# A change to a kernel

A Trainium2 kernel in raw Bass. Each change is traced through the code before it is run; then its result is given, and at the end why.

## The inputs

From the reference program:

~~~python
D_MODEL = 1024
BATCH = 1
SEQ = 2048
DEPTH = 1
MEM_LEN = 256
SB_HEADS = 4
SB_HEAD_DIM = 128
SB_WIDTH = SB_HEADS * SB_HEAD_DIM
Q_BLOCK = 128
POOL_WINDOWS = (2, 4, 8, 16)
POOL_GROUPS = 4
POOL_GROUP_DIM = 128
POOL_WIDTH = POOL_GROUPS * POOL_GROUP_DIM
LRU_BLOCKS = 8
LRU_BLOCK_DIM = 64
LRU_WIDTH = LRU_BLOCKS * LRU_BLOCK_DIM
CONV_WIDTH = 4
LRU_C = 8.0
XA_HEADS = 4
XA_HEAD_DIM = 128
XA_WIDTH = XA_HEADS * XA_HEAD_DIM
N_BRANCH = 4
BRANCH_WIDTH = 512
DN_ALPHA = (2 * DEPTH) ** 0.25
DN_BETA = (8 * DEPTH) ** -0.25
LN_EPS = 1e-5
SPLIT_SIZES = (SB_WIDTH, SB_WIDTH, SB_WIDTH, SB_WIDTH, POOL_WIDTH, POOL_WIDTH, LRU_WIDTH, LRU_WIDTH, XA_WIDTH, XA_WIDTH, N_BRANCH * D_MODEL)
IN_WIDTH = 10 * 512 + N_BRANCH * D_MODEL
kernel_name = 'hybrid_stickbreak_pool_rglru_memxattn'
_drawn_inputs = setup_inputs
def setup_inputs(seed: int = 0) -> dict:
    key = jax.random.key(seed)
    ks = jax.random.split(key, 20)
    f32 = jnp.float32
    nrm = lambda k, shape, fan_in, mult=1.0: jax.random.normal(k, shape, f32) * (fan_in ** -0.5) * mult
    x = jax.random.normal(ks[0], (BATCH, SEQ, D_MODEL), f32)
    mem = jax.random.normal(ks[1], (BATCH, MEM_LEN, D_MODEL), f32)
    w_in = nrm(ks[2], (DEPTH, D_MODEL, IN_WIDTH), D_MODEL)
    w_pool = nrm(ks[3], (DEPTH, POOL_GROUPS, POOL_GROUP_DIM, POOL_GROUP_DIM), POOL_GROUP_DIM)
    pool_scale = 1.0 + 0.02 * jax.random.normal(ks[4], (DEPTH, POOL_WIDTH), f32)
    conv_w = nrm(ks[5], (DEPTH, CONV_WIDTH, LRU_WIDTH), CONV_WIDTH)
    conv_b = 0.01 * jax.random.normal(ks[6], (DEPTH, LRU_WIDTH), f32)
    w_rg = nrm(ks[7], (DEPTH, LRU_BLOCKS, LRU_BLOCK_DIM, LRU_BLOCK_DIM), LRU_BLOCK_DIM)
    b_rg = 0.01 * jax.random.normal(ks[8], (DEPTH, LRU_WIDTH), f32)
    w_ig = nrm(ks[9], (DEPTH, LRU_BLOCKS, LRU_BLOCK_DIM, LRU_BLOCK_DIM), LRU_BLOCK_DIM)
    b_ig = 0.01 * jax.random.normal(ks[10], (DEPTH, LRU_WIDTH), f32)
    a_c = jax.random.uniform(ks[11], (DEPTH, LRU_WIDTH), f32, minval=0.9, maxval=0.999)
    sig = a_c ** (1.0 / LRU_C)
    lru_L = jnp.log(sig) - jnp.log1p(-sig)
    w_mem_kv = nrm(ks[12], (DEPTH, D_MODEL, 2 * XA_WIDTH), D_MODEL)
    w_branch = nrm(ks[13], (DEPTH, N_BRANCH, BRANCH_WIDTH, D_MODEL), BRANCH_WIDTH, DN_BETA)
    w_out = nrm(ks[14], (DEPTH, D_MODEL, D_MODEL), D_MODEL, DN_BETA)
    ln_g = 1.0 + 0.02 * jax.random.normal(ks[15], (DEPTH, D_MODEL), f32)
    ln_b = 0.02 * jax.random.normal(ks[16], (DEPTH, D_MODEL), f32)
    return {'x': x, 'mem': mem, 'w_in': w_in, 'w_pool': w_pool, 'pool_scale': pool_scale,
            'conv_w': conv_w, 'conv_b': conv_b, 'w_rg': w_rg, 'b_rg': b_rg, 'w_ig': w_ig, 'b_ig': b_ig,
            'lru_L': lru_L, 'w_mem_kv': w_mem_kv, 'w_branch': w_branch, 'w_out': w_out,
            'ln_g': ln_g, 'ln_b': ln_b}
def setup_inputs(seed=0):
    import zlib
    import numpy as np
    out = dict(_drawn_inputs(seed))
    spreads = {}
    factors = {'mem': 6.048,
     'pool_scale': 200.0,
     'conv_b': 200.0,
     'b_rg': 200.0,
     'b_ig': 200.0,
     'w_mem_kv': 5.701,
     'ln_g': 23.431,
     'ln_b': 23.421,
     'conv_w': 25.984,
     'w_rg': 64.0,
     'w_ig': 37.592,
     'lru_L': 44.536}
    for name, (base, spread) in spreads.items():
        noise = np.random.default_rng([zlib.crc32(name.encode()), seed]).standard_normal(out[name].shape)
        drawn = base * np.exp(spread * noise) if base else spread * noise
        out[name] = __import__('jax').numpy.asarray(drawn.astype(out[name].dtype))
    for name, factor in factors.items():
        out[name] = (out[name] * factor).astype(out[name].dtype)
    return out
~~~

## The kernel

This version passes the check below. Parts that the changes do not touch are left out, as marked.

~~~python
from contextlib import ExitStack
import concourse.bass as bass
from concourse import mybir
F32 = mybir.dt.float32
F32R = mybir.dt.float32r
ALU = mybir.AluOpType
ACT = mybir.ActivationFunctionType
AX_X = mybir.AxisListType.X
P = 128
SEQ = 2048
D = 1024
MEM = 256
HALVES = 2
T = SEQ // HALVES
C = 512
NC = T // C
KD = D // P
HEADS = 4
KB = HEADS
NB = 4
FT = D // P
TB = T // P
# ... lines 23 to 34 left out
SQUARE = 32
GROUPS = P // SQUARE
# ... lines 37 to 42 left out
PAIRS = 36
# ... lines 44 to 53 left out
LO_ORDER = ((0, 1, 2, 3, 4, 6, 5, 7, 10, 8, 9, 11, 12, 13), (4, 5, 0, 1, 2, 3, 6, 7, 8, 9, 10, 11, 12, 13))
BLOCKS = C // P
# ... lines 56 to 62 stand in the diff
def wait_if(engine, semaphore, count):
    if count > 0:
        engine.wait_ge(semaphore, count)
def steps_of(half):
    out = []
    for c in range(NC):
        own = half * NC + c
        for k in range(own, -1, -1):
            for j in range(BLOCKS):
                out.append((c, k, j, C - P * (j + 1) if k == own else 0, k == own, k == 0))
    return out
STEPS = [steps_of(h) for h in range(HALVES)]
NS = [len(s) for s in STEPS]
ENDS = [[max(i for i, step in enumerate(s) if step[0] == c) for c in range(NC)] for s in STEPS]
# ... lines 77 to 82 stand in the diff
    return (half * HEADS + h) * ND + sum(step[4] for step in STEPS[half][:s + 1])
def filling(half, h):
# ... lines 85 to 90 left out
def with_values(s):
    return s >= TAIL + 2 and s % BLOCKS in (0, BLOCKS - 1)
def share_of(half, h, s):
    if half and h + 1 == HEADS and 0 < s < 5:
        return 8
    return 1 + (s % BLOCKS == 0) if with_values(s) else 6 if half and s >= NS[half] else 4 if half else 2
def halves_filled(half, h, s):
    n = 2 * len(filling(half, h))
    whole = sum(share_of(half, h, t) for t in range(NS[half] + TAIL))
    part = sum(share_of(half, h, t) for t in range(min(s + 1, NS[half] + TAIL)))
# ... lines 101 to 106 left out
    for name, first, n in (("head", 0, 0), ("merge", M0, 0), ("pool", POOL0, 1), ("merge", M1, 1), ("lru", LRU0, 2),
                           ("merge", M2, 2), ("xa", XA0, 3), ("merge", M3, 3)):
# ... lines 109 to 111 left out
def build(nc, xt, xrow, memt, w8, w4, wgate, wpool, prm, cst, ln_g, ln_b, out):
    with ExitStack() as ctx:
        base = (nc.sbuf_base + 31) // 32 * 32
        KIB = 1024
        def at(name, kib, shape, dt=F32):
            return nc.alloc_sbuf_tensor_at(name, [P] + shape, dt, offset=base + int(kib * KIB))
        def sem(name):
            return ctx.enter_context(nc.semaphore(name))
        XBH = [at(f"XBH{b}", 8 * PLACE[b], [2, C], F32R) for b in range(NU)]
        XBL = [at(f"XBL{b}", 8 * PLACE[b] + 4, [2, C], F32R) for b in range(NU)]
# ... lines 122 to 125 left out
        SR = at("SR", 138, [2 * KD, P])
        R = 148
# ... lines 128 to 134 stand in the diff
        IDENT = at("IDENT", RC + 1, [P])
        NEVER = at("NEVER", RC + 1.5, [P])
        COUNT = at("COUNT", RC + 2, [len(WINDOWS), HALO])
        PRM = at("PRM", RC + 2.25, [KB, P_ALL])
# ... lines 139 to 144 left out
        ST = [at(f"ST{i}", R + 4 * i, [T]) for i in range(3)]
        STL = [at(f"STL{i}", R + 4 * i, [T], F32R) for i in range(3)]
        KHT = [at(f"KHT{i}", R + 12 + 4 * i, [T], F32R) for i in range(2)]
        QH = at("QH", R + 20, [T], F32R)
# ... lines 149 to 160 stand in the diff
        PS = [at(f"PS{i}", R + 32 + 4.0625 * i, [HALO + T]) for i in range(2)]
        PLH = at("PLH", R + 40.125, [T], F32R)
        PLL = at("PLL", R + 44.125, [T], F32R)
        PU = at("PU", R + 48.25, [HALO + T])
        PG = [at(f"PG{i}", R + 52.3125 + 4 * i, [T]) for i in range(2)]
        WPR = at("WPR", R, [HEADS, P])
        WPH = at("WPH", R + 2, [HEADS, P], F32R)
        WPL = at("WPL", R + 28, [HEADS, P], F32R)
        LI_ = [at(f"LI{i}", R + k, [T]) for i, k in enumerate((0, 4, 44.03125))]
        LR_ = [at(f"LR{i}", R + k, [T]) for i, k in enumerate((28, 8, 52.0625))]
        LI, LR = [LI_[i] for i in (0, 1, 0, 2)], [LR_[i] for i in (0, 1, 0, 2)]
# ... lines 172 to 178 stand in the diff
        PTH = [at(f"PTH{c}", R + k, [MEM // P, C], F32R) for c, k in enumerate((44, 60.25))]
        PTL = [at(f"PTL{c}", R + k, [MEM // P, C], F32R) for c, k in enumerate((0, 64.25))]
        XQL = at("XQL", R + 48, [T], F32R)
# ... lines 182 to 184 left out
        PB_LAST = [at(f"PBL{c}", R + k, [C // P * MEM]) for c, k in enumerate((32, 52))]
        KM = [at(f"KM{i}", R + 68.25 + i, [MEM], F32R) for i in range(2)]
        VM = [at(f"VM{i}", R + k, [MEM // P, P], F32R) for i, k in enumerate((70.25, 28))]
        WO = [[at(f"WO{i}H", 32 * i, [KD, C], F32R), at(f"WO{i}L", 32 * i + 16, [KD, C], F32R)] for i in range(2)]
        MERGED = at("MERGED", 64, [FT, T])
        MH = [at(f"MH{i}", 96 + 4 * i, [KD, P], F32R) for i in range(2)]
        ML = [at(f"ML{i}", 104 + 4 * i, [KD, P], F32R) for i in range(2)]
        LNG = at("LNG", R + 28, [D])
        LNB = at("LNB", R + 16, [D])
        RES = [at(f"RES{i}", R + k, [D]) for i, k in enumerate((20, 64.25, 24))]
        OR = [at(f"OR{i}", k, [KD, P]) for i, k in enumerate((112, 116, 120, 134, 124, 138, 128, 142))]
# ... lines 196 to 198 left out
        MW = at("MW", 32, [MEM_TILES, KD, P])
        MRAW = at("MRAW", R + 8, [KD, MEM])
        KMA = [at(f"KMA{i}", R + 24 + 4 * i, [HEADS, MEM], F32R) for i in range(2)]
# ... lines 202 to 208 stand in the diff
        km_keep = nc.dram_tensor("km_keep", (2, P, HEADS * MEM), F32).ap()
        vm_keep = nc.dram_tensor("vm_keep", (2, P, HEADS * MEM), F32).ap()
# ... lines 211 to 213 left out
        ZZ, JX, AO = bank("ZZ", 2), bank("JX"), bank("AO", 2)
        Z0, Z1, ACC, OB = ZZ[:, 0:C], ZZ[:, C:2 * C], AO[:, 0:C], AO[:, C:2 * C]
        ZB, TB_ = [Z0, Z1], [JX, ACC]
        BR = [[Z0, Z1], [ACC, OB]]
        KBANK = [ACC, OB, JX, J[2]]
        ROWS = J + [JX, Z0, Z1, ACC, OB]
        LAST_ROWS = [ROWS[7], ROWS[0]]
# ... lines 221 to 226 left out
        m_in, mw_first = [sem(f"m_in{i}") for i in range(4)], sem("mw_first")
        mv_first, mv_second = sem("mv_first"), sem("mv_second")
# ... lines 229 to 239 stand in the diff
        sig, sil, y_f, y_hi, y_lo = sem("sig"), sem("sil"), sem("y_f"), sem("y_hi"), sem("y_lo")
        b_raw, b_hi, b_lo = [sem(f"b_raw{i}") for i in range(2)], sem("b_hi"), sem("b_lo")
# ... lines 242 to 247 left out
        r_in, i_in, l_in = sem("r_in"), sem("i_in"), sem("l_in")
# ... lines 249 to 259 left out
        o_out = [sem(f"o_out{i}") for i in range(3)]
# ... lines 261 to 266 left out
        def y_count(half, n, h=KB):
            return half * NB * KB * NC + (n * KB + h) * NC
        def f_count(half, n, f=FT):
            return (half * NB + n) * FT + f
        def add_count(half, n, f=FT):
# ... lines 272 to 300 left out
        def places(half, of):
            return of[half], of[half + 1], of[(half + 2) % 3]
# ... lines 303 to 316 left out
        def _(sp):
# ... lines 318 to 332 left out
            def keep_queries(g):
                hh = g // PAIRS * HEADS + g % PAIRS // 2
                sp.wait_ge(ad_done, 4 * g + 2)
                sp.dma_start(pk_q[hh // HEADS, hh % HEADS], places(hh // HEADS, ST)[0][:]).then_inc(q_kept, 16)
            def keep_keys(g):
                half, h = g // PAIRS, g % PAIRS // 2
                hh = half * HEADS + h
                for part, of in enumerate((KHT[h % 2], places(half, STL)[1])):
                    sp.wait_ge(k_lo, hh + 1)
                    sp.dma_start(pk_k[h, :, half * NC:(half + 1) * NC, part, :],
                                 of[:].bitcast(F32).rearrange("p (c n) -> p c n", n=C)).then_inc(k_kept, 16)
# ... lines 344 to 353 stand in the diff
                    sp.wait_ge(k_kept, 32 * (half * HEADS + h + 1))
                wait_if(sp, z_done, BLOCKS * (n - 1))
                sp.dma_start(KC[n % 2][:].bitcast(F32), pk_k[h, :, k ^ 1]).then_inc(k_in[n % 2], 16)
# ... lines 357 to 370 stand in the diff
                head = l < 2 * HEADS
                if i == 1 and l + 1 < PAIRS and g != PAIRS:
# ... lines 373 to 381 left out
            def pair(g, after={}, first=0):
                for i in range(first, PIECES):
# ... lines 384 to 386 left out
            def attention(half, h):
                ns, fill = NS[half], beside(half, h)
                for g, i in fill[:filled(half, h, -1)]:
                    piece(g, i)
                for s in range(ns + TAIL + 1):
                    if s == ns + 1 and h + 1 == HEADS:
# ... lines 393 to 397 left out
                    if s == 1 and h in (1, 2):
                        sp.wait_ge(y_f, y_count(half, 0, h))
# ... lines 400 to 407 stand in the diff
                        load_k(half, h + 1, s - ns)
                    if s:
# ... lines 410 to 437 left out
            def order_gates(half, h):
# ... lines 439 to 447 left out
                first, second = Y[HEADS - 1][:], XC[(h + 1) % 2][:]
# ... lines 449 to 468 left out
            def move_blocks(half, h):
# ... lines 470 to 473 left out
                for c in range(NC):
                    sp.wait_ge(pb_kept[c], 16 * (hh + 1))
                    rows = pk_t[c].rearrange("(i r) (g x) -> g r i x", i=GROUPS, g=GROUPS)
                    for g in range(GROUPS):
                        to = PR[c][SQUARE * g:SQUARE * (g + 1)].rearrange("p t m -> p (t m)")
# ... lines 479 to 627 left out
        def _(pe):
            def pass3(to, w, x, first):
                (wh, wl), (xh, xl) = w, x
                nc.tensor.matmul(to, wh, xh, start=first, stop=True, skip_group_check=True)
                nc.tensor.matmul(to, wh, xl, start=False, stop=True, skip_group_check=True)
                return nc.tensor.matmul(to, wl, xh, start=False, stop=True, skip_group_check=True)
# ... lines 634 to 638 left out
            ONE, SUMMED, TWO = (WH1, WL1), (WHS, WLS), (WH2, WL2)
            def piece(g, i, ks=(0, 1)):
# ... lines 641 to 669 left out
                to, w, w0 = ((a, ONE, 0), (c, SUMMED, 0), (d, ONE, 4), (a, SUMMED, 4), (c, SUMMED, 8), (a, SUMMED, 12),
                             (d, TWO, 0))[i // 2]
                mm = block_product(to, w, w0 + i % 2 * 2, i, i in (0, 2, 4, 12), ks)
# ... lines 673 to 681 left out
            for h in range(HEADS):
                pe.wait_ge(big_raw[h] if h else mw_first, 16)
                for k in range(KD):
# ... lines 685 to 688 left out
                    mm = nc.tensor.matmul(KBANK[h][:, 0:MEM], MW[:, h, k, :], MRAW[:, k, :], start=k == 0,
                                          stop=k == KD - 1)
                mm.then_inc(mk_done, 1)
            def memory_all_values(m, ks):
                to = BR[0][m][:].rearrange("p (h d) -> p h d", h=HEADS)
                for k in ks:
                    if m == 0 and k in (0, KD // 2):
                        pe.wait_ge(mv_second if k else mv_first, 16 * HEADS)
                    mm = nc.tensor.matmul(to, MRAW[:, k, m * P:(m + 1) * P], MW[:, HEADS:, k, :], start=k == 0,
                                          stop=k == KD - 1)
                if ks.stop == KD:
                    mm.then_inc(mv_done, 1)
            def scores(half, h, s):
                gs = first_step(half, h) + s
                c, k, j, a, diag, end = STEPS[half][s]
                n = gs // BLOCKS
# ... lines 705 to 711 left out
                wait_if(pe, scan_done, gs - 1)
                q = slice(c * C + j * P, c * C + (j + 1) * P)
                pass3(ZB[gs % 2][:, 0:C - a], (QH[:, q], QL[:, q]), (KC[n % 2][:, 0, a:C], KC[n % 2][:, 1, a:C]), True
                      ).then_inc(z_done, 1)
            def turned(half, h, s):
                gs = first_step(half, h) + s
# ... lines 718 to 726 stand in the diff
                n, gp = first_group(half, h) + i // 2, 2 * first_group(half, h) + i
                c, k, j, a, diag, end = STEPS[half][2 * i]
# ... lines 729 to 739 stand in the diff
                ns, fill = NS[half], filling(half, h)
                for g, i in fill[:filled(half, h, -1)]:
                    piece(g, i)
                for s in range(ns + TAIL + 1):
                    if s < ns:
                        scores(half, h, s)
                    first = with_values(s) and s < ns + TAIL and s % BLOCKS != 0
                    if first:
                        values(half, h, 2 * ((s - TAIL - 2) // BLOCKS))
                    for k in range(halves_filled(half, h, s - 1), halves_filled(half, h, s)):
                        piece(*fill[k // 2], (k % 2,))
                    if with_values(s) and s < ns + TAIL and not first:
                        values(half, h, 2 * ((s - TAIL - 2) // BLOCKS) + 1)
                    if 0 <= s - TURN < ns:
                        turned(half, h, s - TURN)
            def branch(half, n, i):
                for p in range(2):
# ... lines 757 to 759 left out
                    for k in range(KB):
                        if f == 0:
                            pe.wait_ge(y_lo, (half * NB + n) * KB + k + 1)
                        for m, (w, y) in enumerate(((BH, YH), (BH, YL), (BL, YH))):
                            for c in range(NC):
                                mm = nc.tensor.matmul(BR[p][c][:], w[p][:, k, :], y[k][:, c * C:(c + 1) * C],
                                                      start=(k == 0 and m == 0), stop=(k == KB - 1 and m == 2))
                    mm.then_inc(branch_done, 1)
# ... lines 768 to 775 left out
            def mixing(half, h):
# ... lines 777 to 780 left out
                for c in range(NC):
                    s = slice(c * C, (c + 1) * C)
                    mm = pass3([Z0, Z1][c][:], (WPH[:, h, :], WPL[:, h, :]), (PLH[:, s], PLL[:, s]), True)
                mm.then_inc(mix_done, 1)
            def gates(half, h):
# ... lines 786 to 791 left out
                for c in range(NC):
                    for b in range(2):
                        rows = slice(b * P // 2, (b + 1) * P // 2)
                        mm = nc.tensor.matmul(BR[b][c][:], WGR[rows, :], XC[h % 2][rows, c * C:(c + 1) * C], start=True,
# ... lines 796 to 798 left out
            def memory_scores(half, h):
# ... lines 800 to 805 left out
                for c in range(NC):
                    for t in range(C // P):
                        q = slice(c * C + t * P, c * C + (t + 1) * P)
                        to = BR[c][t // 2][:, (t % 2) * MEM:(t % 2 + 1) * MEM]
                        mm = pass3(to, (XQH[:, q], XQL[:, q]), (KM[0][:], KM[1][:]), True)
# ... lines 811 to 822 left out
            for half in range(HALVES):
# ... lines 824 to 845 left out
                def part_of(t, part, ks):
                    to = ROWS[(2 * t + part) % 8]
                    for k in ks:
                        mm = pass3(to[:], (MH[t % 2][:, k, :], ML[t % 2][:, k, :]), (WO[part][0][:, k, :],
# ... lines 850 to 874 left out
                def last_quarter(e):
                    s, (hi, lo) = slice(e * QUARTER, (e + 1) * QUARTER), WO[1]
                    for k in range(KD):
                        mm = pass3(LAST_ROWS[e][:, 0:QUARTER], (MH[(TB - 1) % 2][:, k, :], ML[(TB - 1) % 2][:, k, :]),
# ... lines 879 to 892 left out
        def _(act):
# ... lines 894 to 897 left out
            def first_tile(g):
# ... lines 899 to 902 left out
                nc.scalar.copy(WH1[:], RAW[0][:]).then_inc(w_hi, 1)
            def sums_of(g, second):
# ... lines 905 to 907 left out
                nc.scalar.copy(WHS[:, k, :], SR[:, k, :]).then_inc(w_hi, 1)
            def second_tile(g):
                act.wait_ge(w_raw[1], 16 * (g + 1))
                wait_if(act, pr_done, PRODUCTS * g)
                nc.scalar.copy(WH2[:], RAW[1][:, 4:8, :]).then_inc(w_hi, 1)
# ... lines 913 to 917 left out
            def room(g, p):
                kind, n, i = stage_of(g)
                half = g // PAIRS
                if kind == "head":
                    hh = half * HEADS + i // 2
# ... lines 923 to 935 stand in the diff
                    if i == 0:
                        if half and not p:
                            act.wait_ge(q_kept, 16 * HEADS * (half + 1))
# ... lines 939 to 951 stand in the diff
                elif kind == "merge":
                    gates_read(half, n - 1, 2 * i + p + 4)
# ... lines 954 to 980 left out
            def shared(g, p, c, bank, made):
                act.wait_ge(pr_done, PRODUCTS * g + made)
                nc.scalar.copy(dest(g)[p][:, c * C:(c + 1) * C], J[(g + bank) % 2][:]).then_inc(cp_done, 1)
            def piece(g, i):
# ... lines 985 to 1003 left out
                elif i == 9 and not last and not quiet(g + 1):
# ... lines 1005 to 1016 stand in the diff
                if h >= 2:
# ... lines 1018 to 1020 left out
                nc.scalar.copy(KHT[h % 2][:], places(half, ST)[1][:]).then_inc(k_hi, 1)
            def pair(g, after={}, first=0):
                for i in range(first, PIECES):
# ... lines 1024 to 1030 left out
            def unit_hi(half, u):
                raw, hi, lo = unit(half, u)
# ... lines 1033 to 1081 left out
            def shares(half, h, s):
                gs = first_step(half, h) + s
                c, k, j, a, diag, end = STEPS[half][s]
# ... lines 1085 to 1091 left out
                wait_if(act, w_done, gs - 1)
                if h == 0 and s < 2:
                    wait_if(act, o_ready, TB * half)
                nc.scalar.activation(SHARE[gs % 2][:, 0:n], ZB[gs % 2][:, 0:n], ACT.Sigmoid).then_inc(share_done, 1)
            def turned_hi(half, h, s):
                gs = first_step(half, h) + s
                c, k, j, a, diag, end = STEPS[half][s]
                n = j + 1 if diag else BLOCKS
                act.wait_ge(wt_done, gs + 1)
                wait_if(act, pv_done, gs // 2 - 1)
                nc.scalar.copy(WTH[:, gs // 2 % 2, 0:n, j % 2 * P:(j % 2 + 1) * P], TB_[gs % 2][:, 0:n * P].rearrange("p (b q) -> p b q", q=P)
                               ).then_inc(wt_hi, 1)
            def load_queries(half, h):
                act.wait_ge(q_kept, 16 * (half * HEADS + h + 1))
                wait_if(act, z_done, first_step(half, h))
                if h == 0:
                    act.wait_ge(x_lo, NU * (half + 1))
                    act.wait_ge(mk_kept, 64)
                    wait_if(act, o_out[2], 16 * 2 * half)
                act.dma_start(QR[:], pk_q[half, h]).then_inc(q_in, 16)
            def split_queries(half, h):
                act.wait_ge(q_in, 16 * (half * HEADS + h + 1))
                if h == 0:
                    wait_if(act, o_out[0], 16 * 3 * half)
                nc.scalar.mul(QH[:], QR[:], SCALE).then_inc(q_hi, 1)
            def attention(half, h):
                ns, fill = NS[half], beside(half, h)
# ... lines 1119 to 1121 left out
                act.wait_ge(k_kept, 32 * (half * HEADS + h + 1))
                silu_of(half, 0, h, half * PAIRS + 2 * h + 1, places(half, ST)[0][:])
# ... lines 1124 to 1133 stand in the diff
                        for g, i in fill[filled(half, h, s - 2):filled(half, h, s - 1)]:
                            piece(g, i)
            def split_b(half, n, f):
# ... lines 1137 to 1144 left out
                nc.scalar.copy(BH[f % 2][:], BRAW[f % 2][:]).then_inc(b_hi, 1)
# ... lines 1146 to 1149 left out
            def split_y(half, n, heads=range(KB)):
# ... lines 1151 to 1157 left out
                for h in heads:
                    nc.scalar.copy(YH[h][:], Y[h][:]).then_inc(y_hi, 1)
            def split_out(half, k):
                act.wait_ge(big_raw[k], 16 * (half + (2 if k < HEADS else 1)))
                act.wait_ge(pr_done, PRODUCTS * PAIRS * (half + 1))
                nc.scalar.copy(WO[k // 4][0][:, :, (k % 4) * P:(k % 4 + 1) * P], OR[k][:]).then_inc(wo_hi, 1)
# ... lines 1164 to 1373 left out
        def _(dve):
# ... lines 1375 to 1380 left out
            def unit_lo(half, u):
                raw, hi, lo = unit(half, u)
# ... lines 1383 to 1421 left out
            def turn_values(g):
# ... lines 1423 to 1425 left out
                _, to, v = places(g // PAIRS, ST)
                for c in range(NC):
# ... lines 1428 to 1438 stand in the diff
                dve.wait_ge(w_hi, 4 * g + 1)
                wait_if(dve, a_lo, g)
                k = slice(parts[0] * 4, parts[-1] * 4 + 4)
                low = V_.tensor_tensor(WL1[:, k, :], RAW[0][:, k, :], WH1[:, k, :].bitcast(F32), ALU.subtract)
                if parts[-1]:
                    low.then_inc(a_lo, 1)
            def rest_of_sums(g, second):
# ... lines 1446 to 1449 left out
                V_.tensor_tensor(WLS[:, k, :], SR[:, k, :], WHS[:, k, :].bitcast(F32), ALU.subtract).then_inc(s_lo, 1)
            def rest_of_second(g):
                dve.wait_ge(w_hi, 4 * g + (4 if sums_first(g) else 3))
                V_.tensor_tensor(WL2[:], RAW[1][:, 4:8, :], WH2[:].bitcast(F32), ALU.subtract).then_inc(t_lo, 1)
            def rest_keys(g):
# ... lines 1455 to 1457 left out
                V_.tensor_tensor(places(half, STL)[1][:], places(half, ST)[1][:], KHT[h % 2][:].bitcast(F32), ALU.subtract
                                 ).then_inc(k_lo, 1)
            def piece(g, i):
# ... lines 1461 to 1470 left out
                if i == 9 and quiet(g + 1):
# ... lines 1472 to 1479 stand in the diff
                    if i in after:
                        after[i]()
            def silu(half, n, h, raw):
                dve.wait_ge(sig, (half * NB + n) * KB + h + 1)
                y = Y[h if n else 2 + h % 2][:]
                V_.scalar_tensor_tensor(y, y, 1.0, raw, ALU.add, ALU.mult).then_inc(sil, 1)
            def keys_rest(h):
                dve.wait_ge(mk_hi, h + 1)
                V_.tensor_tensor(by_group(KMA[1][:, h, :]), by_tile(KBANK[h][:, 0:MEM]),
                                 by_group(KMA[0][:, h, :].bitcast(F32)), ALU.subtract).then_inc(mk_free, 1)
            def first_sums(second):
                a11, a12, a21, a22 = RAW[0][:, 0:4], RAW[0][:, 4:8], RAW[1][:, 0:4], RAW[1][:, 4:8]
                if not second:
# ... lines 1493 to 1495 left out
                    V_.tensor_tensor(SR[:, 4:8], SR[:, 0:4], a11, ALU.subtract).then_inc(s_raw, 1)
                    dve.wait_ge(s_raw, 2)
                    V_.tensor_tensor(SR[:, 8:12], a12, SR[:, 4:8], ALU.subtract).then_inc(s_raw, 1)
                else:
                    V_.tensor_tensor(SR[:, 12:16], a11, a21, ALU.subtract).then_inc(s_raw, 1)
# ... lines 1501 to 1527 left out
            def decay_rates():
# ... lines 1529 to 1536 left out
                for k in range(17, 0, -2):
                    link(V_.tensor_tensor(acc, acc, u, ALU.mult))
                    link(V_.tensor_scalar(acc, acc, 1.0 / k, None, ALU.add))
                link(V_.tensor_tensor(acc, acc, t, ALU.mult))
                link(V_.tensor_scalar(acc, acc, -2.0 * LRU_C, None, ALU.mult))
                link(V_.tensor_scalar(e, L, 0.0, LRU_C, ALU.min, ALU.mult))
                link(V_.tensor_tensor(PRM[:, :, P_NSP], acc, e, ALU.add))
                link(V_.tensor_scalar(PRM[:, :, P_NSPH], PRM[:, :, P_NSP], 0.5, None, ALU.mult))
                link(V_.tensor_scalar(PRM[:, :, P_BR:P_BI + 1], PRM[:, :, P_BR:P_BI + 1], 0.5, None, ALU.mult))
                link(V_.memset(HSTATE[:], 0.0))
            def masked(half, h, s):
                gs = first_step(half, h) + s
                a = STEPS[half][s][3]
                dve.wait_ge(z_done, gs + 1)
                z = ZB[gs % 2][:, 0:P]
                V_.tensor_tensor(z, z, NEVER[:], ALU.add).then_inc(z_masked, 1)
            def remainder(half, h, s):
# ... lines 1554 to 1565 stand in the diff
                c, k, j, a, diag, end = STEPS[half][s]
                n, p, q = j + 1 if diag else BLOCKS, gs // 2 % 2, slice(j % 2 * P, (j % 2 + 1) * P)
                if h == 0 and s < 2:
                    wait_if(dve, o_out[1], 16 * 3 * half)
                dve.wait_ge(wt_hi, gs + 1)
                wait_if(dve, pv_done, gs // 2 - 1)
                V_.tensor_tensor(WTL[:, p, 0:n, q], TB_[gs % 2][:, 0:n * P].rearrange("p (b q) -> p b q", q=P),
                                 WTH[:, p, 0:n, q].bitcast(F32), ALU.subtract).then_inc(wt_lo, 1)
            def output(half, h, c):
                dve.wait_ge(pv_done, 2 * (first_group(half, h) + (ENDS[half][c] + 1) // BLOCKS))
                dve.wait_ge(sil, half * NB * KB + h + 1)
                y = Y[2 + h % 2][:, c * C:(c + 1) * C]
                V_.tensor_tensor(y, OB[:], y, ALU.mult).then_inc(y_f, 1)
            def rest_queries(half, h):
                dve.wait_ge(q_hi, half * HEADS + h + 1)
                V_.scalar_tensor_tensor(QL[:], QR[:], SCALE, QH[:].bitcast(F32), ALU.mult, ALU.subtract
                                        ).then_inc(q_lo, 1)
            def attention(half, h):
                ns, fill = NS[half], beside(half, h)
                rest_queries(half, h)
                if h == 0:
                    V_.memset(KEEP[:, :, 0:1], 1.0).then_inc(ones_made, 1)
                if h:
                    output(half, h - 1, 1)
                silu(half, 0, h, places(half, ST)[0][:])
                for g, i in fill[:filled(half, h, -1)]:
                    piece(g, i)
                for s in range(ns + TAIL + 1):
                    if 1 <= s <= ns:
                        remainder(half, h, s - 1)
                    if s < ns and STEPS[half][s][4]:
                        masked(half, h, s)
# ... lines 1598 to 1605 stand in the diff
                        piece(g, i)
            def gated(half, n, f):
# ... lines 1608 to 1611 left out
                for c in range(NC):
                    s = slice(c * C, (c + 1) * C)
                    to = GT[f % 4][:, s] if n else MB[f % 2][:, s]
                    mm = V_.scalar_tensor_tensor(to, GT[f % 4][:, s], 1.0, BR[f % 2][c][:], ALU.add, ALU.mult)
                mm.then_inc(mu_done, 1)
            def add(half, n, f):
# ... lines 1618 to 1622 left out
                to = MERGED[:, f, :] if n == NB - 1 and f >= KEPT else MB[f % 2][:]
                V_.tensor_tensor(to, MB[f % 2][:], GT[f % 4][:], ALU.add).then_inc(merged, 1)
            def rest_y(half, n, heads=range(KB)):
                for h in heads:
                    dve.wait_ge(y_hi, (half * NB + n) * KB + h + 1)
                    V_.tensor_tensor(YL[h][:], Y[h][:], YH[h][:].bitcast(F32), ALU.subtract).then_inc(y_lo, 1)
# ... lines 1629 to 1663 left out
            def rest_out(half, k):
                s = slice((k % 4) * P, (k % 4 + 1) * P)
                hi, lo = (w[:, :, s] for w in WO[k // 4])
                dve.wait_ge(wo_hi, FT * half + k + 1)
                V_.tensor_tensor(lo, OR[k][:], hi.bitcast(F32), ALU.subtract).then_inc(wo_dve, 1)
            def windows(half, h, levels):
# ... lines 1670 to 1679 left out
                for m in levels:
                    if m <= h:
                        cur, nxt, lo, sh = PS[(m + 1) % 2] if m else PU, PS[m % 2], (2 << m) - 1, 1 << m
# ... lines 1683 to 1922 left out
        def _(pool):
# ... lines 1924 to 1979 left out
            def pair(g, after={}, first=0):
                for i in range(first, PIECES):
# ... lines 1982 to 1984 left out
            def weights(half, h, s):
                gs = first_step(half, h) + s
                c, k, j, a, diag, end = STEPS[half][s]
# ... lines 1988 to 1994 stand in the diff
                for g, i in fill[:filled(half, h, -1)]:
                    piece(g, i)
                for s in range(ns + TAIL + 1):
                    if 1 <= s <= ns:
# ... lines 1999 to 2002 left out
            def rest_b(half, n, f):
# ... lines 2004 to 2006 left out
                G_.tensor_tensor(BL[f % 2][:], BRAW[f % 2][:], BH[f % 2][:].bitcast(F32), ALU.subtract).then_inc(b_lo, 1)
# ... lines 2008 to 2041 left out
            def rest_out(half, k):
                s = slice((k % 4) * P, (k % 4 + 1) * P)
                hi, lo = (w[:, :, s] for w in WO[k // 4])
# ... lines 2045 to 2096 left out
    order = [j * HEADS + h for h in range(HEADS) for j in range(4)]
# ... lines 2098 to 2134 left out
~~~

## The check

Each version is built for the chip and then run in the instruction-level simulator with its race detector on. The run must end, and the outputs must be finite and agree with the reference within bounds. A version can fail by a data race, a semaphore race, a deadlock, NaN or inf, wrong values, a read of memory that it has not written, or a refusal by the build. The simulator fills memory that was never written with NaN and refuses most reads of bytes that still belong to an earlier tile.

## Change 1, to the kernel above

~~~diff
--- before.py
+++ after.py
@@ -56,7 +56,8 @@
 HALF = C // 2
 KEPT = 4
 LAST, QUARTER = 896, D // 4
-TURN, TAIL = 3, 5
+TURN, SPLIT, TAIL = 2, 4, 5
+SLOTS, SHIFTS = 3, 5
 LEAD = ((4, 4, 4, 4), (4, 2, 2, 2))
 AHEAD, BESIDE = 6, 3
 PROMPT = (4, 5, 8, 9)
@@ -77,6 +78,9 @@
 ND = NC * BLOCKS
 def first_step(half, h):
     return half * HEADS * NS[0] + h * NS[half]
+def rest_place(half, s):
+    c, k, j, a, diag, end = STEPS[half][s]
+    return SHIFTS - (s - (ENDS[half][c - 1] + 1 if c else 0)) // SLOTS + a
 def first_group(half, h):
     return first_step(half, h) // BLOCKS
 def diagonals(half, h, s):
@@ -128,7 +132,7 @@
         RC = R + 71.25
         Y = [at(f"Y{h}", R + k, [T]) for h, k in enumerate((20, 24, 12, 16))]
         YL = [at(f"YL{h}", R + k, [T], F32R) for h, k in enumerate((20, 24, 12, 16))]
-        B = R + 48.03125
+        B = R + 48.09375
         BRAW = [at(f"BRAW{i}", B + 2 * i, [KB, P]) for i in range(2)]
         BH = [at(f"BH{i}", B + 4 + 2 * i, [KB, P], F32R) for i in range(2)]
         BL = [at(f"BL{i}", B + 8 + 2 * i, [KB, P], F32R) for i in range(2)]
@@ -149,12 +153,13 @@
         QL = at("QL", R + 24, [T], F32R)
         QR = at("QR", R + 24, [T])
         SHARE = [at(f"SHARE{i}", R + 28 + 2 * i, [C]) for i in range(2)]
-        REST = at("REST", R + 32, [BLOCKS, C + 2])
-        WTH = at("WTH", R + 40.03125, [2, BLOCKS, HALF], F32R)
-        KC = [at(f"KC{i}", R + 48.03125 + 4 * i, [2, C], F32R) for i in range(2)]
-        KEEP = at("KEEP", R + 56.03125, [2, C + 2])
-        WTL = at("WTL", R + 60.0625, [2, BLOCKS, HALF], F32R)
-        VC = at("VC", R + 68.0625, [2, P, BLOCKS], F32R)
+        REST = at("REST", R + 32, [SLOTS, SHIFTS + C + 1])
+        VRAW = at("VRAW", R + 38.09375, [C])
+        WTH = at("WTH", R + 40.09375, [2, BLOCKS, HALF], F32R)
+        KC = [at(f"KC{i}", R + 48.09375 + 4 * i, [2, C], F32R) for i in range(2)]
+        KEEP = at("KEEP", R + 56.09375, [2, C + 2])
+        WTL = at("WTL", R + 60.125, [2, BLOCKS, HALF], F32R)
+        VC = at("VC", R + 68.125, [BLOCKS, 2, P], F32R)
         GT = [ST[1], ST[2], ST[0], at("GT3", R + 28, [T])]
         YH = [at(f"YH{h}", R + k, [T], F32R) for h, k in enumerate((40, 32, 36, 44))]
         MB = [at(f"MB{i}", R + 60.25 + 4 * i, [T]) for i in range(2)]
@@ -172,7 +177,7 @@
         XC = [at(f"XC{i}", R + 32 + 4 * i, [T]) for i in range(2)]
         LU_ = [at(f"LU{i}", R + k, [4 + T]) for i, k in enumerate((48.03125, 40))]
         LG = [at(f"LG{i}", R + 52.0625 + 4 * i, [T]) for i in range(2)]
-        LA, LT = at("LA", R + 60.0625, [T]), at("LT", R + 64.0625, [T])
+        LA, LT = at("LA", R + 60.125, [T]), at("LT", R + 64.125, [T])
         WGR = at("WGR", R + 68.25, [P])
         XQH = at("XQH", R + 32, [T], F32R)
         PR = [at(f"PR{c}", R + 36 + 4 * c, [C // P, MEM]) for c in range(NC)]
@@ -202,7 +207,7 @@
         VMA = [at(f"VMA{i}", R + k, [HEADS, MEM // P, P], F32R) for i, k in enumerate((16, 64.25))]
         pk_q = nc.dram_tensor("pk_q", (HALVES, HEADS, P, T), F32).ap()
         pk_k = nc.dram_tensor("pk_k", (HEADS, P, SEQ // C, 2, C), F32).ap()
-        pk_v = nc.dram_tensor("pk_v", (HEADS, 2, P, SEQ // P, P), F32).ap()
+        pk_v = nc.dram_tensor("pk_v", (HEADS, P, SEQ // P, P), F32).ap()
         pk_y = nc.dram_tensor("pk_y", (2, P, T), F32).ap()
         pk_t = nc.dram_tensor("pk_t", (NC, P, C // P * MEM), F32).ap()
         pk_m = nc.dram_tensor("pk_m", (FT, P, T), F32).ap()
@@ -229,11 +234,11 @@
         mk_hi, mk_kept = sem("mk_hi"), sem("mk_kept")
         mk_done, mk_free, mv_done, mv_free = sem("mk_done"), sem("mk_free"), sem("mv_done"), sem("mv_free")
         q_kept, k_kept, y_kept = sem("q_kept"), sem("k_kept"), sem("y_kept")
-        v_kept = [sem("v_hi_kept"), sem("v_lo_kept")]
+        v_kept = sem("v_kept")
         k_hi, k_lo, q_in, q_hi, q_lo = sem("k_hi"), sem("k_lo"), sem("q_in"), sem("q_hi"), sem("q_lo")
         k_in, v_in = [sem(f"k_in{i}") for i in range(2)], sem("v_in")
         y_back = sem("y_back")
-        v_tr, v_hi, v_blk = sem("v_tr"), sem("v_hi"), sem("v_blk")
+        v_tr, vc_hi, vc_lo = sem("v_tr"), sem("vc_hi"), sem("vc_lo")
         z_done, z_masked, share_done = sem("z_done"), sem("z_masked"), sem("share_done")
         scan_done, w_done, ones_made = sem("scan_done"), sem("w_done"), sem("ones_made")
         wt_done, wt_hi, wt_lo, pv_done = sem("wt_done"), sem("wt_hi"), sem("wt_lo"), sem("pv_done")
@@ -344,10 +349,9 @@
             def keep_values(g):
                 half, h = g // PAIRS, g % PAIRS // 2
                 hh = half * HEADS + h
-                for part, of in ((1, places(half, STL)[1]), (0, places(half, STL)[2])):
-                    sp.wait_ge(v_blk, hh + 1)
-                    sp.dma_start(pk_v[h, part, :, half * TB:(half + 1) * TB],
-                                 of[:].bitcast(F32).rearrange("p (b m) -> p b m", m=P)).then_inc(v_kept[part], 16)
+                sp.wait_ge(v_tr, NC * (hh + 1))
+                sp.dma_start(pk_v[h, :, half * TB:(half + 1) * TB, :],
+                             places(half, ST)[1][:].rearrange("p (b m) -> p b m", m=P)).then_inc(v_kept, 16)
             def load_k(half, h, i):
                 n, k = first_group(half, h) + i, STEPS[half][BLOCKS * i][1]
                 if i == 0:
@@ -357,14 +361,11 @@
             def load_v(half, h, i):
                 n, k = first_group(half, h) + i, STEPS[half][BLOCKS * i][1]
                 if i == 0:
-                    for kept in v_kept:
-                        sp.wait_ge(kept, 16 * (half * HEADS + h + 1))
-                    if h == 0:
-                        wait_if(sp, o_out[1], 16 * 3 * half)
-                wait_if(sp, pv_done, 2 * n)
+                    sp.wait_ge(v_kept, 16 * (half * HEADS + h + 1))
+                wait_if(sp, vc_lo, n)
                 for q in range(GROUPS):
-                    rows = pk_v[h, :, :, GROUPS * (k ^ 1) + q].rearrange("s (i x) m -> x (s i) m", i=GROUPS)
-                    to = VC[SQUARE * q:SQUARE * (q + 1)].bitcast(F32).rearrange("x s (i r) b -> x (s i) (r b)", i=GROUPS)
+                    rows = pk_v[h, :, GROUPS * (k ^ 1) + q].rearrange("(i x) m -> x i m", i=GROUPS)
+                    to = VRAW[SQUARE * q:SQUARE * (q + 1)].rearrange("x (i m) -> x i m", i=GROUPS)
                     sp.dma_start(to, rows).then_inc(v_in, 16)
             def piece(g, i):
                 half, l = g // PAIRS, g % PAIRS
@@ -400,8 +401,8 @@
                         sp.dma_start(pk_y[h - 1], Y[h + 1][:]).then_inc(y_kept, 16)
                     if s == 1:
                         load_v(half, h, 0)
-                    elif BLOCKS < s <= ns and s % BLOCKS == 0:
-                        load_v(half, h, s // BLOCKS - 1)
+                    elif BLOCKS < s < ns and s % BLOCKS == BLOCKS - 1:
+                        load_v(half, h, s // BLOCKS)
                     if BLOCKS <= s and s % BLOCKS == 0 and s + BLOCKS < ns:
                         load_k(half, h, s // BLOCKS + 1)
                     if s in (ns, ns + 1) and h + 1 < HEADS:
@@ -718,9 +719,9 @@
                 c, k, j, a, diag, end = STEPS[half][s]
                 pe.wait_ge(w_done, gs + 1)
                 wait_if(pe, wt_lo, gs - 1)
-                n = C - a
+                n, first = C - a, rest_place(half, s)
                 for b in range(n // P):
-                    w = REST[:, j, n - P * (b + 1):n - P * b]
+                    w = REST[:, gs % SLOTS, first + n - P * (b + 1):first + n - P * b]
                     mm = nc.tensor.transpose(TB_[gs % 2][:, b * P:(b + 1) * P], w, IDENT[:])
                 mm.then_inc(wt_done, 1)
             def values(half, h, i):
@@ -729,11 +730,11 @@
                 if diag and j == 0:
                     wait_if(pe, y_f, y_count(half, 0, h) + c)
                 pe.wait_ge(wt_lo, 2 * (gp + 1))
-                pe.wait_ge(v_in, 16 * GROUPS * (n + 1))
+                pe.wait_ge(vc_lo, n + 1)
                 blocks = j + 2 if diag else BLOCKS
                 for b in range(blocks):
                     q = P if diag and b == j + 1 else 0
-                    mm = pass3(OB[:, j * P + q:j * P + HALF], (VC[:, 0, :, BLOCKS - 1 - b], VC[:, 1, :, BLOCKS - 1 - b]),
+                    mm = pass3(OB[:, j * P + q:j * P + HALF], (VC[:, BLOCKS - 1 - b, 0, :], VC[:, BLOCKS - 1 - b, 1, :]),
                                (WTH[:, gp % 2, b, q:HALF], WTL[:, gp % 2, b, q:HALF]), diag and j == 0 and b == 0)
                 mm.then_inc(pv_done, 1)
             def attention(half, h):
@@ -923,13 +924,13 @@
                     if half and i < 2:
                         act.wait_ge(x_lo, NU * half + (LO_ORDER[half].index(T1 + 1) + 1 if i == 0 else NU))
                     if i % 2 == 0 and p:
-                        wait_if(act, v_kept[1], 16 * hh)
+                        wait_if(act, v_kept, 16 * hh)
                     elif i % 2 == 0 and i:
                         act.wait_ge(sil, half * NB * KB + i // 2)
                     elif i % 2 and p:
                         act.wait_ge(q_kept, 16 * (hh + 1))
                     elif i % 2:
-                        wait_if(act, v_kept[0], 16 * hh)
+                        wait_if(act, v_tr, NC * hh)
                 elif kind == "merge" and i >= 2:
                     gates_read(half, n, 2 * i + p - 4)
                 elif kind == "merge" and n == 0:
@@ -939,13 +940,13 @@
                             act.wait_ge(sil, half * NB * KB + HEADS)
                         elif half or not p:
                             act.wait_ge(k_kept, 32 * HEADS * (half + 1))
-                            act.wait_ge(v_kept[1], 16 * HEADS * (half + 1))
+                            act.wait_ge(v_kept, 16 * HEADS * (half + 1))
                         else:
-                            act.wait_ge(v_kept[0], 16 * HEADS * (half + 1))
+                            act.wait_ge(v_tr, NC * HEADS * (half + 1))
                     elif p:
                         act.wait_ge(w_done, S_END[half])
                     elif half:
-                        act.wait_ge(v_kept[0], 16 * HEADS * (half + 1))
+                        act.wait_ge(v_tr, NC * HEADS * (half + 1))
                     else:
                         act.wait_ge(q_kept, 16 * HEADS * (half + 1))
                         act.wait_ge(sil, half * NB * KB + HEADS)
@@ -1005,12 +1006,13 @@
                     sums_of(g + 1, False)
                 elif i == 11:
                     shared(g, 1, 0, 0, 6)
-                if g % PAIRS < 2 * HEADS and g % 2 and i == 10:
-                    values_hi(g)
-            def values_hi(g):
-                hh = g // PAIRS * HEADS + g % PAIRS // 2
-                act.wait_ge(v_tr, NC * (hh + 1))
-                nc.scalar.copy(places(g // PAIRS, STL)[2][:], places(g // PAIRS, ST)[1][:]).then_inc(v_hi, 1)
+            def values_hi(half, h, i):
+                n = first_group(half, h) + i
+                act.wait_ge(v_in, 16 * GROUPS * (n + 1))
+                wait_if(act, pv_done, 2 * n)
+                if h == 0 and i == 0:
+                    wait_if(act, o_out[1], 16 * 3 * half)
+                nc.scalar.copy(VC[:, :, 0, :], VRAW.rearrange("p (m b) -> p b m", b=BLOCKS)).then_inc(vc_hi, 1)
             def split_keys(g):
                 half, h = g // PAIRS, g % PAIRS // 2
                 act.wait_ge(ad_done, 4 * g)
@@ -1124,10 +1126,12 @@
                 for g, i in fill[:filled(half, h, -1)]:
                     piece(g, i)
                 for s in range(ns + TAIL + 1):
-                    if 0 <= s - TURN - 1 < ns:
-                        turned_hi(half, h, s - TURN - 1)
+                    if 0 <= s - SPLIT < ns:
+                        turned_hi(half, h, s - SPLIT)
                     if s < ns:
                         shares(half, h, s)
+                    if TAIL < s < ns + BLOCKS and s % BLOCKS == 2:
+                        values_hi(half, h, s // BLOCKS - 1)
                     if s == ns and h + 1 < HEADS:
                         load_queries(half, h + 1)
                     if s:
@@ -1428,11 +1432,11 @@
                     t = slice(c * C, (c + 1) * C)
                     V_.transpose(to[:, t].rearrange("p (q x b) -> p b q x", q=GROUPS, b=BLOCKS),
                                  v[:, t].rearrange("p (b n) -> p b n", b=BLOCKS)).then_inc(v_tr, 1)
-            def rest_values(g):
-                hh = g // PAIRS * HEADS + g % PAIRS // 2
-                dve.wait_ge(v_hi, hh + 1)
-                _, lo, hi = places(g // PAIRS, STL)
-                V_.tensor_tensor(lo[:], places(g // PAIRS, ST)[1][:], hi[:].bitcast(F32), ALU.subtract).then_inc(v_blk, 1)
+            def values_lo(half, h, i):
+                n = first_group(half, h) + i
+                dve.wait_ge(vc_hi, n + 1)
+                V_.tensor_tensor(VC[:, :, 1, :], VRAW.rearrange("p (m b) -> p b m", b=BLOCKS), VC[:, :, 0, :].bitcast(F32),
+                                 ALU.subtract).then_inc(vc_lo, 1)
             def rest_of_first(g, parts=(0, 1)):
                 if g > GLAST:
                     return
@@ -1472,8 +1476,6 @@
                     rest_of_sums(g + 1, False)
                 if l < 2 * HEADS and l % 2 and i == 10:
                     turn_values(g)
-                if l < 2 * HEADS and l % 2 and i == 12:
-                    rest_values(g)
             def pair(g, after={}, first=0):
                 for i in range(first, PIECES):
                     piece(g, i)
@@ -1554,12 +1556,14 @@
                 gs = first_step(half, h) + s
                 c, k, j, a, diag, end = STEPS[half][s]
                 dve.wait_ge(share_done, gs + 1)
-                n, before = C - a, C - STEPS[half][s - BLOCKS][3]
+                n, before = C - a, rest_place(half, s - BLOCKS) + C - STEPS[half][s - BLOCKS][3]
                 if h == 0 and s < 2:
                     dve.wait_ge(ones_made, half + 1)
-                wait_if(dve, wt_done, gs - BLOCKS + 1)
-                V_.tensor_tensor_scan(REST[:, j, 0:n + 1], KEEP[:, gs % 2, 0:n + 1], ZB[gs % 2][:, 0:1].broadcast_to([P, n + 1]),
-                                      1.0 if diag else REST[:, j, before:before + 1], ALU.mult, ALU.bypass
+                wait_if(dve, wt_done, gs - SLOTS + 1)
+                first = rest_place(half, s)
+                V_.tensor_tensor_scan(REST[:, gs % SLOTS, first:first + n + 1], KEEP[:, gs % 2, 0:n + 1],
+                                      ZB[gs % 2][:, 0:1].broadcast_to([P, n + 1]),
+                                      1.0 if diag else REST[:, (gs - BLOCKS) % SLOTS, before:before + 1], ALU.mult, ALU.bypass
                                       ).then_inc(scan_done, 1)
             def turned_lo(half, h, s):
                 gs = first_step(half, h) + s
@@ -1598,8 +1602,10 @@
                     pieces = fill[filled(half, h, s - 2):filled(half, h, s - 1)] if s else []
                     while pieces and pieces[0][1] in PROMPT:
                         piece(*pieces.pop(0))
-                    if 0 <= s - TURN - 1 < ns:
-                        turned_lo(half, h, s - TURN - 1)
+                    if 0 <= s - SPLIT < ns:
+                        turned_lo(half, h, s - SPLIT)
+                    if TAIL < s < ns + BLOCKS and s % BLOCKS == 2:
+                        values_lo(half, h, s // BLOCKS - 1)
                     if s == ENDS[half][0] + TAIL + 1:
                         output(half, h, 0)
                     for g, i in pieces:
@@ -1988,7 +1994,8 @@
                 n = C - a
                 pool.wait_ge(share_done, gs + 1)
                 pool.wait_ge(scan_done, gs + 1)
-                w = REST[:, j, 0:n]
+                first = rest_place(half, s)
+                w = REST[:, gs % SLOTS, first:first + n]
                 G_.tensor_tensor(w, w, SHARE[gs % 2][:, 0:n], ALU.mult).then_inc(w_done, 1)
             def attention(half, h):
                 ns, fill = NS[half], beside(half, h)
~~~

### Trace

1. The diff, in order.
 - Constants: TURN 3→2, SPLIT=4 new, TAIL stays 5; SLOTS=3, SHIFTS=5.
 - `rest_place` is new.
 - B moves by 0.0625 KiB. REST becomes [3, 518], VRAW [512] is new; WTH, KC, KEEP, WTL, VC, LA and LT move; VC becomes [BLOCKS, 2, P].
 - `pk_v` loses its hi/lo dimension. `v_kept` becomes one semaphore; `v_hi`, `v_blk` go; `vc_hi`, `vc_lo` come.
 - SP: `keep_values` stores the raw turned values; `load_v` fills VRAW, waits `vc_lo`, and runs at s=4i+3 from i=1 on.
 - PE: `turned` reads slot `gs % SLOTS`; `values` waits `vc_lo`.
 - ACT: the waits of `room`, and `values_hi` per group. DVE: `values_lo`, the scan. Pool: the REST slice.

2. Space, relative to R in KiB. REST is 3·518·4 = 6216 B, 32 to 38.0703. VRAW is 38.09375 to 40.09375, WTH to 48.09375, KC to 56.09375. KEEP is 4112 B, to 60.1094; WTL 60.125 to 68.125; VC 4096 B, to 72.125. IDENT starts at RC+1 = 72.25, so it is clear. What stands in RC to RC+1 is left out; VC already reached 72.0625. LA ends at 64.125, LT at 68.125, WGR starts at 68.25. B ends at 60.09375, before MB at 60.25.

3. Bounds of `rest_place`. A chunk has at most 16 steps (half 1, c=1), so r//3 runs 0 to 5 and the shift 5 to 0. With a+n=512, the last scan element is at 5−q+512, at most 517 of 518. A diagonal with j=0 starts at 5+384 and writes 129 elements, to 517. For s<4 the `before` expression uses a negative index, but diagonals take 1.0 instead. In bounds.

4. Does the carry live through slot reuse? Step s reads the carry of s−4 in slot (gs−4)%3, which step gs−1 also writes. The carry is at 517−q(r−4). Step r−1 has q(r−1) = q(r−4)+1, so its top write is one element lower. With r=4: step 0's carry is at 517, step 3 ends at 516. With r=15: step 11 (q=3) is at 514, step 14 (q=4) ends at 513. Pool's product for gs−1 excludes even its own top element. The carry survives because "SHIFTS - (s - ...) // SLOTS + a" drops one element per reuse.

5. At a chunk start (r=0) the scan writes up to 517 again, in the slot whose old carry scan gs−2 read. Is that read finished? `shares` for gs has "wait_if(act, w_done, gs - 1)", which means weights gs−2 are done and so scan gs−2; the scan waits "share_done, gs + 1". Ordered. For the slot body, "wait_if(dve, wt_done, gs - SLOTS + 1)" needs the transposes of gs−3, its last user. The same wait covers the same-engine read of the carry written by scan gs−4.

6. Can TURN=2 make a cycle? PE iteration s ends in turned(s−2). It needs w_done for s−2 (Pool and DVE iteration s−1) and wt_lo up to step s−4 (DVE iteration s). DVE iteration s first runs remainder(s−1), needing turned(s−4) from PE iteration s−2, then masked(s), needing scores(s), which PE issued earlier in iteration s. Its prompt pieces come from `filled(s - 2):filled(s - 1)`, PE iteration s−1 work. turned_hi(s−4) on ACT starts iteration s and needs no PE iteration later than s−1. No edge leads back to turned(s−2). The interior waits of some pieces are left out.

7. TB_ banks: turned(gs) waits wt_lo ≥ gs−1, so the lo read of gs−2 is complete, and it followed the hi read through `wt_hi`. The JX and ACC reuse stays ordered under the earlier issue.

8. Value groups. `values_hi`/`values_lo` run at s=4i+6: half 0 at 6, 10, 14 (i=0,1,2), half 1 at 6 to 30 (i=0 to 6). Loads: i=0 at s=1, then s=7, 11 in half 0 and 7 to 27 in half 1. PE values of group i run at 4i+7 and 4i+8. All 3 and 7 groups are covered.

9. Handshake. Load n waits vc_lo ≥ n, so hi and lo of n−1 have read VRAW. ACT waits v_in ≥ 64(n+1); no other group's DMAs are then in flight, so the count is unambiguous. ACT also waits pv_done ≥ 2n before rewriting VC; lo waits vc_hi, PE waits vc_lo. For i=1, ACT iteration 10 waits for values of PE iteration 8, and the SP load at 7 waits for DVE iteration 6. No cycle.

10. Layout. The block transpose puts feature 32i+x, token 32q+x', block b at partition 32i+x', column q·128+4x+b. The store keeps p, q, m=4x+b. The load places it at VRAW[32q+x', 128i+4x+b] = VRAW[token, 4·feature+b]. "p (m b) -> p b m" gives block b, feature m, and PE reads VC[:, 3−b, part, :], the same index as before. The raw data stays fp32; hi is rounded by the ACT copy, lo is raw minus hi. The numbers agree.

11. Removed waits. Is the k destination (places[1]) free? It waits v_kept ≥ 16·hh, the store of the turned values. The v destination (places[2]) is now read only by the transpose, so v_tr ≥ 2·hh suffices. Merge n=0: half 0 GT0=ST1 waits v_kept, GT1=ST2 waits v_tr; half 1 GT1=ST2 waits v_kept, GT2=ST0 waits v_tr. Each matches its role under the rotation.

12. VRAW lies under YH[2] (R+36 to R+40), and SP no longer waits o_out[1]. Can half 1's first VRAW load meet the last branch matmuls? SP issues load_k of that head first, behind "k_kept"; it lands on KC, over BH/BL, read by the same last matmuls as YH. The VRAW load follows it on SP and waits v_kept for the half-1 head too. RES[1] ends at R+68.25 and touches VC, not VRAW; its wait moved to `values_hi`, the first VC writer. After attention, y_f follows pv_done and so vc_lo, before YH is written.

13. Operands. ACT and DVE see 3-D SBUF patterns with dim 0 as partitions, at fp32-aligned offsets; the transpose's odd fp32 start is element-aligned, which the Trainium skill's SBUF page permits. `VRAW.rearrange` is called on the tensor without `[:]`, unlike its neighbours; tensors are described as offering rearrange, so no refusal follows, though it is a small build risk.

14. Weighing. No fault was followed to an end. The riskiest new access is the carry read from slot (gs−4)%3 after step gs−1 reused it; the shift in `rest_place` closes it, with the wt_done wait. What remains is unseen: piece-internal waits under the tighter TURN, and the bytes below IDENT. The forecast is a pass.

Verdict before the run: it passes the check (chance of passing: 80 in 100).

### Result

The version failed with a data race.

~~~text
RaceCondition: Single-core race (core 0)
WRITE(BRAW1_103) without proper synchronization with prior op WRITE(LR2_161) that updates r_in to 112, but this WRITE only waited on r_in >= 96. Both are SDMA packets (numbered per (queue, engine) ring, over the whole run, in the order their producers registered them): prior is packets on HWDGE queue of SP (qSPDynamicHW) engines 0,1,2,3,4,5,6,7,8,9,10,11,12,13,14,15 (#213 on engine 0); current is packets on HWDGE queue of SP (qSPDynamicHW) engines 0,1,2,3,4,5,6,7,8,9,10,11,12,13,14,15 (#218 on engine 0): the two DMAs spray these bytes over their engines differently (or the simulator does not k [cut]
Prior Instruction I-652 :  SP DMACopy wait:S[sil]>=11 out=[dt.float32@LR2_161_set:[[1024, 64], [1, 1024]]] in=[dt.float32@Y3_97_set:[[1024, 64], [1, 1024]]] queue=qSPDynamicHW mode=Copy oob_is_err=True cce_op=AluOpType.bypass single_packet=False ant_dge_precooked=False  update:S[r_in]+=16
Current Instruction I-660 :  SP DMACopy wait:S[b_lo]>=16 out=[dt.float32@BRAW1_103_set:[[512, 128], [1, 512]]] in=[dt.float32@w4_set+1114112:[[512, 128], [1, 512]]] queue=qSPDynamicHW mode=Copy oob_is_err=True cce_op=AluOpType.bypass single_packet=False ant_dge_precooked=True  update:S[b_raw1]+=16
~~~

## Trying a fix

The message pairs an SP load of BRAW1 with the earlier SP copy from Y3 into LR2. That copy raises r_in to 112, while the load has waited only on r_in >= 96. Relative to R, BRAW1 is B + 2 and 2 KiB long. The change "B = R + 48.09375" moved its end from 52.03125 to 52.09375, but LR2 still starts at 52.0625, so they share 32 bytes. The wait b_lo >= 16 covers two branches of eight tiles, and the early load of the third now meets a gate buffer it used to clear. LG0 starts at the same 52.0625 and has the same slip. A repair can restore disjoint bytes. Moving B back would put BRAW0 under WTH, which ends at 48.09375. Moving LR2 and both LG to the new grid needs no wait: LG1 ends at 60.09375, before LA at 60.125. The printed message is cut at its end.

~~~diff
--- before.py
+++ after.py
@@ -173,9 +173,9 @@
         WPL = at("WPL", R + 28, [HEADS, P], F32R)
         LI_ = [at(f"LI{i}", R + k, [T]) for i, k in enumerate((0, 4, 44.03125))]
-        LR_ = [at(f"LR{i}", R + k, [T]) for i, k in enumerate((28, 8, 52.0625))]
+        LR_ = [at(f"LR{i}", R + k, [T]) for i, k in enumerate((28, 8, 52.09375))]
         LI, LR = [LI_[i] for i in (0, 1, 0, 2)], [LR_[i] for i in (0, 1, 0, 2)]
         XC = [at(f"XC{i}", R + 32 + 4 * i, [T]) for i in range(2)]
         LU_ = [at(f"LU{i}", R + k, [4 + T]) for i, k in enumerate((48.03125, 40))]
-        LG = [at(f"LG{i}", R + 52.0625 + 4 * i, [T]) for i in range(2)]
+        LG = [at(f"LG{i}", R + 52.09375 + 4 * i, [T]) for i in range(2)]
         LA, LT = at("LA", R + 60.125, [T]), at("LT", R + 64.125, [T])
         WGR = at("WGR", R + 68.25, [P])
~~~

BRAW1 ends at 52.09375, exactly where LR2 and LG0 now start. LR2 ends at 56.09375, where LG1 and BL0 start, and LG1 ends before KEEP's end and before LA. The shifted tiles gain no neighbour among the printed buffers, and no count changes. The remaining risk is a second fault that this one hid, chiefly half 1's first VRAW load over YH2 or WTH's new 64 bytes over LU0. A pass is likelier than not. Chance of passing: 77 in 100.

The patched version passed the check.

The run confirms that the moved starts of `LR2` and `LG` pass the check; the patched version was not run on a chip. The patch cures the overlap by separate addresses, adds no wait and gives up nothing of the change. No run tested the `LG` line alone. `LU0` stays at R + 48.03125, so the moved `WTH` now reaches 64 bytes into it; the run reported nothing there. Its start cannot simply follow to R + 48.09375: `LU0` is 4112 bytes long, so it would end at R + 52.109375, 16 bytes into the moved `LR2` and `LG0`.

## Why change 1 failed

What decides the case is a rule of the Trainium skill's DMA page: sharing a queue does not order the writes of two DMAs; a wait for the first one's full completion count does. Within one ring a later packet's write is not ordered after an earlier write, and nothing is ordered across engines.

In the passing kernel disjoint addresses protected these two writes, so no wait was needed. On a chip, either writer's data can be left in the shared bytes. Which consumer then reads wrong values is not run.

The trace in hindsight. Step 2 went wrong. It recorded "B ends at 60.09375, before MB at 60.25" and checked only the end of the whole B region. `BRAW`, `BH` and `BL` are separate buffers with separate lifetimes, and the inner ends moved as well. `LA` and `LT` moved in the diff while `LG` and `LR_` did not, which was a visible cue.

Step 12 is also inaccurate. It puts KC "over BH/BL", but KC0 at R + 48.09375 covers `BRAW` and KC1 covers `BH`; `BL` lies under `KEEP`. Half 1's first group is number 12, so its load goes to KC0, over `BRAW`. Step 12 names only `YH[2]` under VRAW, though VRAW ends at R + 40.09375 and also covers 96 bytes of `YH[0]`. The patched version leaves both as they were and passes.

To carry over. When a base offset moves in a hand-placed SBUF map, recompute the start and end of every buffer derived from it. Compare each with unmoved neighbours of other phases, because a 32-byte gap may be the only thing that keeps two unordered accesses apart, as it did for these two DMAs.
